# Transformer block chain with FFN, several attention variants and per-layer gates

A Trainium2 kernel in Tile, and a series of changes to it. Each change is traced through the code, then its result is given.

The kernel keeps the residual stream as eight `[128, 512]` fp32 tiles and runs a chain of norms, FFNs and attention stages over it. Operands and streamed weights are split into a `hi` and a `lo` F32R part, so that matmuls on TensorE keep close to fp32 accuracy. A Python event heap decides the order in which the code is written: `ev` queues an evacuation step, `pe` advances a model clock, and `need` pops events until a `Pr` is done. Attention stages interleave their steps with a `filler` generator that prepares later projections. Tile derives semaphores and slots from the written order, with 3 `mm`, 2 `sc`, 2 `tp` and 1 `av` PSUM tiles.

## The inputs

The reference program's inputs, by name, type and shape:

~~~text
x: float32 [1, 512, 1024]
mem: float32 [1, 256, 1024]
ffn1_norm: float32 [1, 1024]
ffn1_w_gate: float32 [1, 1024, 2816]
ffn1_w_up: float32 [1, 1024, 2816]
ffn1_w_down: float32 [1, 2816, 1024]
mix_norm: float32 [1, 1024]
w_in: float32 [1, 1024, 3072]
ret_out_norm: float32 [1, 4, 128]
diff_lq1: float32 [1, 64]
diff_lk1: float32 [1, 64]
diff_lq2: float32 [1, 64]
diff_lk2: float32 [1, 64]
diff_out_norm: float32 [1, 4, 128]
w_out: float32 [1, 1024, 1024]
xattn_norm: float32 [1, 1024]
mem_norm: float32 [1, 1024]
xattn_wq: float32 [1, 1024, 1024]
xattn_wkv: float32 [1, 1024, 2048]
xattn_wo: float32 [1, 1024, 1024]
ffn2_norm: float32 [1, 1024]
ffn2_w_gate: float32 [1, 1024, 2816]
ffn2_w_up: float32 [1, 1024, 2816]
ffn2_w_down: float32 [1, 2816, 1024]
final_norm: float32 [1024]
p_2: float32 [2, 1, 512, 256]
norm_g_2: float32 [2, 1024]
na_w_in_2: float32 [1, 1024, 4096]
na_rpb_2: float32 [1, 16, 15, 31]
na_w_out_2: float32 [1, 1024, 1024]
mla_w_in_2: float32 [1, 1024, 1696]
mla_q_norm_2: float32 [1, 384]
mla_w_qb_2: float32 [1, 384, 1536]
mla_kv_norm_2: float32 [1, 256]
mla_w_kvb_2: float32 [1, 256, 2048]
mla_w_out_2: float32 [1, 1024, 1024]
ple_norm_2: float32 [2, 1024]
ple_w_gate_2: float32 [2, 1024, 1024]
ple_w_proj_2: float32 [2, 256, 1024]
final_norm_2: float32 [1024]
~~~

## The kernel

This version passes the check below. Parts that the changes do not touch are left out, as marked.

~~~python
import heapq
import math
from contextlib import ExitStack
import numpy as np
import concourse.bass as bass
import concourse.tile as tile
from concourse import mybir
F32 = mybir.dt.float32
F32R = mybir.dt.float32r
AF = mybir.ActivationFunctionType
OP = mybir.AluOpType
AX = mybir.AxisListType
PSUM = bass.MemoryType.PSUM
P = 128
S = 512
D = 1024
KT = D // P
NM = 256
FF = 2816
FT = FF // P
EPS = 1e-6
NEG = -1e30
NAH = 16
NA_SPANS = ((0, 256, 0), (0, 384, 256), (128, 512, 256), (256, 512, 640))
NA_W = 896
LAMBDA_INIT = 0.8 - 0.6 * math.exp(0.0)
GAINS = ("ffn1_norm", "mix_norm", "xattn_norm", "mem_norm", "ffn2_norm", "final_norm",
         "na_norm", "ple0", "mla_norm", "ple1", "final_norm_2")
def b32(ap):
    return ap.bitcast(F32)
class Pr:
    def __init__(self, done=False):
        self.done = done
class Act:
    def __init__(self, hi, lo, pr=None):
        self.hi, self.lo, self.pr = hi, lo, pr
class Rows:
    def __init__(self, rbtag=None):
        self.rs = self.rb = None
        self.rbtag = rbtag
class Norm(Rows):
    def __init__(self, b, gain, which, slack=(4.0, 1.5)):
        super().__init__()
        self.slack = slack
        self.b, self.which = b, which
        self.g = b.gains[gain]
        self.acts = [Act(None, None, Pr()) for _ in range(KT)]
        self.pr = Pr()
        self.acc = None
        self.k = 0
    def add(self, x, k, delay):
        b, nc = self.b, self.b.nc
        self.k += 1
        if self.which:
            a = self.acts[k]
            def hi():
                t = b.act(self.which, k)
                a.hi, a.lo = t.hi, t.lo
                b.split(a.hi, a.lo, x, 0.0, self.g[:, k:k + 1], a.pr)
            b.ev(delay, hi)
        def sq():
            if k == 0:
                self.acc = b.nrm.tile([P, 512], F32, tag="acc", name=b.nm("acc"), bufs=1)
                nc.scalar.activation(self.acc, x, AF.Square)
                return
            t = b.nrm.tile([P, 512], F32, tag="sq", name=b.nm("sq"), bufs=2)
            nc.scalar.activation(t, x, AF.Square)
            b.ev(0.75, lambda: add(t))
        def add(t):
            (nc.vector if k == KT - 1 else nc.gpsimd).tensor_tensor(self.acc, self.acc, t, OP.add)
            if k == KT - 1:
                b.ev(0.75, lambda: b.rstd_chain(self.acc, 4, D, self, self.pr, self.slack))
        b.ev(delay + (0.75 if self.which else 0.0), sq)
class Builder:
    PSB = {"mm": 3, "sc": 2, "tp": 2, "av": 1}
    def __init__(self, nc, tc, dr, plan):
        self.nc, self.tc, self.dr, self.plan = nc, tc, dr, plan
        self.asked, self.specs, self.woff = [], [], 0
        self.loaded, self.ready, self.wi = {}, {}, 0
        self.uid = 0
        self.clock = 0.0
        self.in_event = None
        self.heap, self.seq = [], 0
        self.filler = None
        self.bufs = {}
    def nm(self, s):
        self.uid += 1
        return f"{s}_{self.uid}"
    def now(self):
        return self.clock if self.in_event is None else self.in_event
    def ev(self, delay, fn, pr=None):
        pr = pr or Pr()
        self.seq += 1
        heapq.heappush(self.heap, (self.now() + delay, self.seq, fn, pr))
        return pr
    def pop(self):
        t, _, fn, pr = heapq.heappop(self.heap)
        old, self.in_event = self.in_event, t if self.in_event is None else max(t, self.in_event)
        fn()
        pr.done = True
        self.in_event = old
    def pe(self, us):
        self.clock += us
        while self.heap and self.heap[0][0] <= self.clock:
            self.pop()
    def need(self, *prs):
        for pr in prs:
            while pr is not None and not pr.done:
                t = self.heap[0][0]
                self.pop()
                if self.in_event is None:
                    self.clock = max(self.clock, t)
# ... lines 113 to 117 left out
    def fill(self, us):
        end = self.clock + us
        while self.filler is not None and self.clock < end:
            if next(self.filler, "end") in ("end", "blocked"):
                return
    def tmp(self, shape=(P, 512), dtype=F32, tag="t", bufs=None):
        return self.tp.tile(list(shape), dtype, tag=tag, name=self.nm(tag), bufs=bufs or self.bufs.get(tag, 2))
    def ps(self, tag="mm"):
        return self.psp.tile([P, 512], F32, tag=tag, name=self.nm(tag), bufs=self.PSB[tag])
    def act(self, which, k):
        hi = self.ap.tile([P, 512], F32R, tag=f"{which}h{k}", name=self.nm(which + "h"), bufs=1)
        lo = self.ap.tile([P, 512], F32R, tag=f"{which}l{k}", name=self.nm(which + "l"), bufs=1)
        return Act(hi, lo)
    def wload(self, i):
        if i in self.loaded:
            return
        pieces = self.plan[i]
        n = sum(len(c) for _, _, c in pieces)
        self.specs.append((self.woff, n, pieces))
        raw = self.wp.tile([P, 1024], F32, tag="raw", name=self.nm("raw"), bufs=self.RAW)
        src = self.dr["wts"][self.woff:self.woff + P * n].rearrange("(p n) -> p n", p=P)
        self.woff += P * n
        self.nc.sync.dma_start(raw[:, :n], src)
        self.loaded[i] = raw, n
    RAW, WSPLIT = 2, 3
    def wsplit(self, i):
        if i in self.ready:
            return
        raw, n = self.loaded[i]
        hi = self.wp.tile([P, 1024], F32R, tag="whi", name=self.nm("whi"), bufs=self.WSPLIT)
        lo = self.wp.tile([P, 1024], F32R, tag="wlo", name=self.nm("wlo"), bufs=self.WSPLIT)
        self.nc.scalar.activation(hi[:, :n], raw[:, :n], AF.Copy)
        pr = self.ev(0.3 + n / 1200, lambda: self.nc.vector.tensor_tensor(lo[:, :n], raw[:, :n], b32(hi[:, :n]),
                                                                         OP.subtract))
        self.ready[i] = Act(hi, lo, pr)
    def wget(self, pieces):
        i = self.wi
        self.wi += 1
        self.asked.append(pieces)
        if self.plan is None:
            self.plan = []
# ... lines 159 to 172 left out
    def wcol(self, name, m, k0=0, nk=KT):
        cols = range(m * P, (m + 1) * P) if isinstance(m, int) else m
        return [(name, (k0 + k) * P, cols) for k in range(nk)]
# ... lines 176 to 190 left out
    def rstd_chain(self, acc, nt, d, out, pr, slack=(0.6, 0.6)):
# ... lines 192 to 199 left out
        def b():
            st["v"] = v = self.sm.tile([P, 4], F32, tag="rv", name=self.nm("rv"), bufs=2)
            nc.vector.tensor_scalar(v[:, :nt], st["ps"][:, :nt], 1.0 / d, EPS, OP.mult, OP.add)
            self.ev(0.25, c)
        def c():
            out.rs = rs = self.sm.tile([P, 4], F32, tag="rs", name=self.nm("rs"), bufs=4)
# ... lines 206 to 217 left out
    def rbtile(self, out):
        if out.rbtag:
            return self.tmp(tag=out.rbtag)
        return self.nrm.tile([P, 512], F32, tag="rb", name=self.nm("rb"), bufs=1)
    def gemm_list(self, items, acts, nk=KT, late=0):
# ... lines 223 to 242 left out
        for pieces, evac in rest:
# ... lines 244 to 246 left out
            evac(ps)
    def gate(self, cond):
        while not cond():
            self.blocked = None
            yield "blocked"
    def available(self, pr):
        self.blocked = pr
        return pr is None or pr.done
    def proj(self, name, ys, xt, nxt, k0=0, nk=KT, scale=None):
        nc = self.nc
        def item(m):
            def evac(ps):
                def add():
                    if scale is None:
                        nc.vector.tensor_tensor(xt[m], xt[m], ps, OP.add)
                    else:
                        nc.vector.scalar_tensor_tensor(xt[m], ps, scale, xt[m], OP.mult, OP.add)
                    if nxt is not None:
                        nxt.add(xt[m], m, 0.75)
                self.ev(0.1, add)
            return self.wcol(name, m, k0, nk), evac
        return self.gemm_list([item(m) for m in range(KT)], ys, nk, late=1)
    def vproj(self, name, cols, acts, ntok, dst, nk=KT, w=None):
# ... lines 270 to 274 left out
        for i in range(ntok):
# ... lines 276 to 289 left out
            dst(i, o)
    def split(self, hi, lo, src, delay=0.1, scale=None, pr=None, n=512):
        nc = self.nc
        pr = pr or Pr()
        def first():
            if scale is None:
                nc.scalar.activation(hi, src, AF.Copy)
# ... lines 297 to 306 left out
    def softmax(self, sp, bias=None, tag="p0", after=None):
# ... lines 308 to 310 left out
        st = self.sm.tile([P, 4], F32, tag="st", name=self.nm("st"), bufs=4)
# ... lines 312 to 337 left out
    def halves(self, t, hh, po, pr):
        nc = self.nc
        r = slice(64 * hh, 64 * hh + 64)
        o = slice(64 - 64 * hh, 128 - 64 * hh)
        def first():
            nc.scalar.activation(t[r, :], po[o, :], AF.Copy)
            self.ev(0.7, second, pr)
# ... lines 345 to 353 left out
    def silu(self, z, ps, n, pr):
        nc = self.nc
        def first():
            self.need(n.pr)
            nc.vector.scalar_tensor_tensor(z, ps, 0.5, n.rb, OP.mult, OP.mult)
            self.ev(0.75, second)
        def second():
            th = self.tmp()
            nc.scalar.activation(th, z, AF.Tanh)
            self.ev(0.75, lambda: nc.vector.scalar_tensor_tensor(z, th, 1.0, z, OP.add, OP.mult), pr)
        self.ev(0.1, first)
    def ffn(self, pre, n, xt, nxt):
        nc, tc = self.nc, self.tc
        with tc.tile_pool(name="ffp", bufs=1) as self.tp:
            self.bufs = {"t": 4}
            f0 = 0
            for gi, G in enumerate((8, 7, 7)):
                hs = [Act(None, None, Pr()) for _ in range(G)]
                def gate(j, st):
                    def evac(ps):
                        def e1():
                            self.need(n.pr)
                            st[j] = g = self.tmp()
                            nc.vector.tensor_tensor(g, ps, n.rb, OP.mult)
                            self.ev(0.75, lambda: nc.scalar.activation(g, g, AF.Silu))
                        self.ev(0.1, e1)
                    return self.wcol(pre + "_w_gate", f0 + j), evac
                def up(j, st):
                    def evac(ps):
                        def e1():
                            self.need(n.pr)
                            u = st[j, "u"] = self.tmp()
                            nc.vector.tensor_tensor(u, ps, n.rb, OP.mult)
                            self.ev(0.75, e2)
                        def e2():
                            g, u = st.pop(j), st.pop((j, "u"))
                            nc.vector.tensor_tensor(u, u, g, OP.mult)
                            a = self.act("y", j)
                            hs[j].hi, hs[j].lo = a.hi, a.lo
                            self.split(a.hi, a.lo, u, 0.75, pr=hs[j].pr)
                        self.ev(0.1, e1)
                    return self.wcol(pre + "_w_up", f0 + j), evac
                st = {}
                items = [x for j in range(G) for x in (gate(j, st), up(j, st))]
                self.run(self.gemm_list(items, n.acts, late=1 if gi == 0 else 0))
                self.run(self.proj(pre + "_w_down", hs, xt, nxt if gi == 2 else None, f0, G, 0.5))
                f0 += G
            self.settle(nxt)
    def mix(self, n, xt, nxt):
        nc, tc = self.nc, self.tc
        with tc.tile_pool(name="mixp", bufs=1) as mp:
# ... lines 405 to 407 left out
            cs = mp.tile([P, 2, 512], F32, name="rcs")
            dma(cs, self.dr["rcs"])
            perm = mp.tile([P, P], F32, name="perm32")
# ... lines 411 to 415 left out
            cm = mp.tile([P, 512], F32, name="cm")
            dma(cm, self.dr["cmask"])
            rg_ = mp.tile([P, 4], F32, name="rgain")
            dma(rg_, self.dr["rgain"])
            dg = mp.tile([P, 4], F32, name="dgain")
            dma(dg, self.dr["dgain"])
            lq = mp.tile([P, 4, 64], F32, name="lq")
            dma(lq, self.dr["lq"])
            lam = mp.tile([P, 4], F32, name="lam")
# ... lines 425 to 437 left out
            R = {}
# ... lines 439 to 444 left out
            def g_v(key, c0):
                vh = mp.tile([P, 4, 256], F32R, tag="vh", name=self.nm("vh"), bufs=2)
                vl = mp.tile([P, 4, 256], F32R, tag="vl", name=self.nm("vl"), bufs=2)
                prs = []
                def dst(i, ps):
                    self.need(n.pr)
                    prs.append(self.split(vh[:, i, :], vl[:, i, :], ps, 0.1, n.rs[:, i:i + 1], n=256))
                yield from self.vproj("w_in", range(c0, c0 + 256), acts, 4, dst)
                R[key] = vh, vl, prs
            def g_qk(m, evac, late=False):
                return self.gemm_list([(self.wcol("w_in", m), evac)], acts)
            def fin(t, tag, delay, key):
                hi = mp.tile([P, 512], F32R, tag=tag + "h", name=self.nm(tag), bufs=2)
                lo = mp.tile([P, 512], F32R, tag=tag + "l", name=self.nm(tag), bufs=2)
                R[key][0].append(Act(hi, lo))
                self.split(hi, lo, t, delay, pr=R[key][1])
            def evac_r(tag, key):
                R[key] = [], Pr()
                def evac(ps):
                    def e1():
                        self.need(n.pr)
                        t = self.tmp()
                        nc.vector.tensor_tensor(t, ps, n.rb, OP.mult)
                        self.ev(0.8, lambda: e2(t))
                    def e2(t):
                        pr = self.ps("tp")
                        nc.tensor.matmul(pr, perm, t, start=True, stop=True)
                        self.clock += 0.86
                        nc.gpsimd.tensor_tensor(self.t2(t), t, cs[:, 0, :], OP.mult)
                        self.ev(1.0, lambda: e3(t, pr))
                    def e3(t, pr):
                        a = self.tmp()
                        nc.vector.tensor_tensor(a, pr, cs[:, 1, :], OP.mult)
                        self.ev(0.75, lambda: e4(t, a))
                    def e4(t, a):
                        nc.vector.tensor_tensor(a, self.t2(t), a, OP.add)
                        fin(a, tag, 0.75, key)
                    self.ev(0.1, e1)
                return evac
            def evac_d(tag, key):
                R[key] = [], Pr()
                def evac(ps):
                    def e1():
                        self.need(n.pr)
                        t = self.tmp()
                        nc.vector.tensor_tensor(t, ps, n.rb, OP.mult)
                        fin(t, tag, 0.75, key)
                    self.ev(0.1, e1)
                return evac
            def g_gate(h):
                def evac(ps):
                    pr = Pr()
                    s = self.tmp(tag="sg")
                    R[f"g{h}"] = s, pr
                    self.silu(s, ps, n, pr)
# ... lines 500 to 509 left out
            def prep():
                yield from self.gemm_list([(self.wcol("w_in", 0), evac_r("q", "q0")),
                                           (self.wcol("w_in", 2), evac_r("k", "k0"))], acts, late=1)
                yield from g_v("rv0", 512)
                yield from g_mark("r0")
                yield from g_gate(0)
                yield from g_v("rv1", 768)
                yield from g_qk(1, evac_r("q", "q1"))
                yield from g_qk(3, evac_r("k", "k1"))
                yield from g_gate(1)
                yield from g_mark("r1")
                yield from g_gate(2)
                yield from g_v("dv0", 2560)
                yield from g_qk(12, evac_d("q", "dq0"))
                yield from g_qk(16, evac_d("k", "dk0"))
                yield from g_mark("d0")
                yield from g_gate(3)
                yield from g_qk(13, evac_d("q", "dq1"))
                yield from g_qk(17, evac_d("k", "dk1"))
                yield from g_mark("d1")
                yield from g_v("dv1", 2816)
                yield from g_qk(14, evac_d("q", "dq2"))
                yield from g_qk(18, evac_d("k", "dk2"))
                yield from g_mark("d2")
                yield from g_qk(15, evac_d("q", "dq3"))
                yield from g_qk(19, evac_d("k", "dk3"))
                yield from g_mark("d3")
                yield from self.proj("w_out", ys, xt, nxt)
            self.filler = prep()
            require("r0")
            lam_()
            def head_norm(po, done):
                nz = Rows("hrb")
                pr = Pr()
# ... lines 544 to 556 left out
            A, PO = {}, {}
            def ret_s(h, j):
# ... lines 559 to 569 left out
                if j % 2 == 0:
                    A[h, j // 2] = (mp.tile([P, 4, 256], F32R, tag="pqh", name=self.nm("ah"), bufs=2),
                                    mp.tile([P, 4, 256], F32R, tag="pql", name=self.nm("al"), bufs=2))
# ... lines 573 to 581 left out
            def ret_av(h, j):
# ... lines 583 to 589 left out
                if j == 3:
                    def done(o, hrb):
                        s, prs_ = R.pop(f"g{h}")
                        self.need(prs_)
# ... lines 594 to 607 left out
            T, PT = {}, {}
            def dif_s(h, i):
# ... lines 610 to 618 left out
                st = self.sm.tile([P, 8], F32, tag="dst", name=self.nm("dst"), bufs=2)
# ... lines 620 to 649 left out
            def dif_t(h, i):
# ... lines 651 to 653 left out
                if b == 0:
                    PT[h, half] = (mp.tile([P, 4, 256], F32R, tag="pqh", name=self.nm("pth"), bufs=2),
                                   mp.tile([P, 4, 256], F32R, tag="pql", name=self.nm("ptl"), bufs=2), [])
# ... lines 657 to 664 left out
            def dif_av(h, half):
# ... lines 666 to 677 left out
                if half == 1:
                    def done(o, hrb):
                        nc.vector.scalar_tensor_tensor(o, o, dg[:, h:h + 1], hrb, OP.mult, OP.mult)
                        self.split(ys[4 + h].hi, ys[4 + h].lo, o, 0.75, pr=ys[4 + h].pr)
# ... lines 682 to 701 left out
    def xattn(self, n, mn, xt, nxt):
        nc, tc = self.nc, self.tc
        with tc.tile_pool(name="xap", bufs=1) as mp:
# ... lines 705 to 707 left out
            mt = mp.tile([P, KT, 2, NM], F32R, name="memr")
            acc = mp.tile([P, NM], F32, name="macc")
# ... lines 710 to 712 left out
            for k in range(KT):
                mem = mp.tile([P, NM], F32, tag="mem", name=self.nm("mem"), bufs=3)
# ... lines 715 to 731 left out
            KV, Q = {}, {}
            def g_kv(h):
                kh = mp.tile([P, 2, NM], F32R, tag="kh", name=self.nm("kh"), bufs=2)
                kl = mp.tile([P, 2, NM], F32R, tag="kl", name=self.nm("kl"), bufs=2)
                vh = mp.tile([P, 2, 256], F32R, tag="vh", name=self.nm("vh"), bufs=2)
                vl = mp.tile([P, 2, 256], F32R, tag="vl", name=self.nm("vl"), bufs=2)
# ... lines 738 to 756 left out
            def g_q(h, late=0):
                qh = mp.tile([P, 2, 512], F32R, tag="qh", name=self.nm("qh"), bufs=2)
                ql = mp.tile([P, 2, 512], F32R, tag="ql", name=self.nm("ql"), bufs=2)
                prs = []
                def item(m):
                    pr = Pr()
                    prs.append(pr)
                    def evac(ps):
                        def e1():
                            self.need(n.pr)
                            t = self.tmp()
                            nc.vector.scalar_tensor_tensor(t, ps, 1.0 / 16.0, n.rb, OP.mult, OP.mult)
                            self.split(qh[:, m, :], ql[:, m, :], t, 0.75, pr=pr)
                        self.ev(0.1, e1)
# ... lines 771 to 773 left out
            def prep():
                yield from g_kv(0)
                yield from g_kv(1)
                for h in range(4):
                    yield from g_q(h)
                    if 1 <= h < 3:
                        yield from g_kv(h + 1)
                yield from self.proj("xattn_wo", ys, xt, nxt)
            def require(d, h):
                while h not in d:
                    if next(self.filler) == "blocked":
                        self.need(self.blocked)
            self.filler = prep()
            steps = [(h, i) for h in range(4) for i in range(4)]
            T, PT = {}, {}
# ... lines 789 to 799 left out
            def t_(h, i):
# ... lines 801 to 803 left out
                if i == 0:
                    PT[h] = (mp.tile([P, 2, 512], F32R, tag="pth", name=self.nm("pth"), bufs=2),
                             mp.tile([P, 2, 512], F32R, tag="ptl", name=self.nm("ptl"), bufs=2), [])
# ... lines 807 to 813 left out
                if b == 1:
                    hi, lo, prs = PT[h]
                    c = slice(half * 256, half * 256 + 256)
                    prs.append(self.split(hi[:, :, c], lo[:, :, c], pt.rearrange("p (j q) -> p j q", q=256), 0.1))
            def av(h):
                hi, lo, prs = PT.pop(h)
                self.need(*prs)
# ... lines 821 to 838 left out
    def pproj(self, i, pp, mp):
        nc = self.nc
        pr = mp.tile([P, 2, 512], F32, name=self.nm("ppT"))
        nc.gpsimd.dma_start(pr, self.dr["pT"][i])
        prr = mp.tile([P, 2, 2, 512], F32R, name=self.nm("ppr"))
# ... lines 844 to 856 left out
    def final1(self, n, xt, x2, nxt, pp):
        nc, tc = self.nc, self.tc
        with tc.tile_pool(name="fnp", bufs=1) as mp:
# ... lines 860 to 874 left out
    def ple(self, i, n, xt, pp, nxt, pre=None):
        nc, tc = self.nc, self.tc
        with tc.tile_pool(name="plep", bufs=1) as mp:
            self.tp = mp
            self.bufs = {"t": 4}
            if pp is None:
                pp = [mp.tile([P, 512], F32, name=self.nm("pp")) for _ in range(KT)]
                self.run(self.pproj(i, pp, mp))
            def item(m):
                def evac(ps):
                    def e1():
                        self.need(n.pr)
                        t = self.tmp()
                        nc.vector.scalar_tensor_tensor(t, ps, 0.5, n.rb, OP.mult, OP.mult)
                        self.ev(0.75, lambda: e2(t))
                    def e2(t):
                        nc.scalar.activation(t, t, AF.Tanh)
                        self.ev(0.7, lambda: e3(t))
                    def e3(t):
                        nc.vector.scalar_tensor_tensor(t, t, 1.0, pp[m], OP.add, OP.mult)
                        nc.vector.tensor_tensor(xt[m], xt[m], t, OP.add)
                        nxt.add(xt[m], m, 1.4)
                    self.ev(0.1, e1)
# ... lines 898 to 903 left out
    def na(self, n, xt, nxt):
        nc, tc = self.nc, self.tc
        with tc.tile_pool(name="nap", bufs=1) as mp:
# ... lines 907 to 910 left out
            V, QK, Z, BT = {}, {}, {}, {}
            def g_v(g):
                v = [mp.tile([P, 512], F32R, tag=f"v{i}", name=self.nm("v"), bufs=2) for i in range(4)]
                v = [t.rearrange("p (h d) -> p h d", d=P) for t in v]
                prs = []
                def dst(i, ps):
                    self.need(n.pr)
                    a = ps.rearrange("p (h d) -> p h d", d=64)
                    prs.append(self.split(v[i][:, :, 0:64], v[i][:, :, 64:128], a, 0.1, n.rs[:, i:i + 1], n=256))
                c0 = 2 * D + g * 256
                yield from self.vproj("na_w_in", range(c0, c0 + 256), acts, 4, dst)
                V[g] = v, prs
            def g_qk(p, late=0):
                out = {}
                pr = [Pr(), Pr()]
                def item(c, tag, pr, scale):
                    def evac(ps):
                        def e1():
                            self.need(n.pr)
                            t = self.tmp()
                            nc.vector.scalar_tensor_tensor(t, ps, scale, n.rb, OP.mult, OP.mult)
                            hi = mp.tile([P, 512], F32R, tag=tag + "h", name=self.nm(tag), bufs=2)
                            lo = mp.tile([P, 512], F32R, tag=tag + "l", name=self.nm(tag), bufs=2)
                            out[tag] = hi, lo
                            self.split(hi, lo, t, 0.75, pr=pr)
                        self.ev(0.1, e1)
                    return self.wcol("na_w_in", c), evac
                yield from self.gemm_list([item(p, "q", pr[0], 0.125), item(8 + p, "k", pr[1], 1.0)], acts, late=late)
                QK[p] = out, pr
            def g_z(p):
                def evac(ps):
                    pr = Pr()
                    z = self.tmp(tag="z")
                    Z[p] = z, pr
                    self.silu(z, ps, n, pr)
                yield from self.gemm_list([(self.wcol("na_w_in", 24 + p), evac)], acts)
            def prep():
                yield from g_qk(0, late=1)
                yield from g_v(0)
                for p in range(8):
                    if p < 7:
                        yield from self.gate(lambda: at["s"] >= p)
                        yield from g_qk(p + 1)
                    yield from self.gate(lambda: at["av"] >= p - 1)
                    if p % 2 == 0:
                        yield from g_z(p)
                        yield from g_z(p + 1)
                    elif p < 7:
                        yield from g_v(p // 2 + 1)
                yield from self.proj("na_w_out", ys, xt, nxt)
            def require(d, h):
                while h not in d:
                    if next(self.filler) == "blocked":
                        self.need(self.blocked)
            self.filler = prep()
            steps = [(p, hh, i) for p in range(8) for hh in range(2) for i in range(4)]
            T, PT, PO, O = {}, {}, {}, {}
            at = {"s": -1, "av": -1}
            def bias(h):
                if h < NAH:
                    BT[h] = mp.tile([P, NA_W], F32, tag="bias", name=self.nm("bias"), bufs=2)
# ... lines 972 to 988 left out
            def t_(p, hh, i):
# ... lines 990 to 994 left out
                if b == 0:
                    PT[p, hh, half] = (mp.tile([P, 3, 256], F32R, tag="pth", name=self.nm("pth"), bufs=2),
                                       mp.tile([P, 3, 256], F32R, tag="ptl", name=self.nm("ptl"), bufs=2), [])
# ... lines 998 to 1007 left out
                prs.append(self.split(hi[:, j0:j0 + nj, c], lo[:, j0:j0 + nj, c], pv, 0.1, n=nj * P))
            def av(p, hh, half):
                hi, lo, prs = PT.pop((p, hh, half))
                v, prv = V[p // 2]
# ... lines 1012 to 1047 left out
    def mla(self, n, xt, nxt):
        nc, tc = self.nc, self.tc
        with tc.tile_pool(name="mlp", bufs=1) as mp:
# ... lines 1051 to 1054 left out
            perm = mp.tile([P, P], F32, name="perm16")
            dma(perm, self.dr["perm16"])
            cs = mp.tile([P, 2, 512], F32, name="mcs")
            dma(cs, self.dr["mcs"])
            qg = mp.tile([P, 3], F32, name="qg")
            dma(qg, self.dr["qg"])
            kg = mp.tile([P, 2], F32, name="kg")
# ... lines 1062 to 1064 left out
            def slot(i):
                return self.ap.tile([P, 512], F32R, tag=free[i], name=self.nm("s"), bufs=1)
            YS = {0: (0, 1), 1: (2, 3), 2: (4, 5), 3: (6, 7), 4: (8, 9), 5: (10, 11), 7: (12, 13)}
            VS = (12, 8, 12, 12)
            ys = [Act(None, None, Pr()) for _ in range(KT)]
            KS, QP, V, QK, Z = [], {}, {}, {}, {}
            lat = [[Act(None, None, Pr()) for _ in range(3)], [Act(None, None, Pr()) for _ in range(2)]]
            cq, ckv = lat
            def rope(t, nr, then, t2):
                def e1():
                    pr = self.ps("tp")
# ... lines 1076 to 1086 left out
            def g_lat(which, c0, nt, g, room, late=0):
                prs = [Pr() for _ in range(nt)]
                acc = None
                hl = mp.tile([P, nt, 2, 512], F32R, name=self.nm("lat"))
                nz = Rows("t")
                pr = Pr()
                def item(m):
                    def evac(ps):
                        def e1():
                            self.need(n.pr)
                            nc.vector.tensor_tensor(room[m], ps, n.rb, OP.mult)
                            self.ev(0.75, e2)
                        def e2():
                            nonlocal acc
                            if m == 0:
                                acc = self.nrm.tile([P, 512], F32, tag="acc", name=self.nm("lacc"), bufs=1)
                                nc.scalar.activation(acc, room[m], AF.Square)
                                prs[m].done = True
                                return
                            sq = self.tmp()
                            nc.scalar.activation(sq, room[m], AF.Square)
                            self.ev(0.7, lambda: e3(sq))
                        def e3(sq):
                            nc.vector.tensor_tensor(acc, acc, sq, OP.add)
                            prs[m].done = True
                            if m == nt - 1:
                                self.ev(0.75, lambda: self.rstd_chain(acc, 4, nt * P, nz, pr))
                                self.ev(4.0, e4)
                        def e4():
                            self.need(pr)
                            for q in range(nt):
                                def e5(q=q):
                                    nc.vector.tensor_tensor(room[q], room[q], nz.rb, OP.mult)
                                    a = lat[which][q]
                                    a.hi, a.lo = hl[:, q, 0, :], hl[:, q, 1, :]
                                    self.split(a.hi, a.lo, room[q], 0.75, g[:, q:q + 1], a.pr)
                                self.ev(0.7 * q, e5)
                        self.ev(0.1, e1)
                    return self.wcol("mla_w_in", c0 + m), evac
                yield from self.gemm_list([item(m) for m in range(nt)], acts, late=late)
            kpr = Pr()
            def g_kpe():
# ... lines 1129 to 1136 left out
                def e2():
                    kp = mp.tile([P, 4, 256], F32R, tag="pth", name=self.nm("kpe"), bufs=2)
                    kp = kp[:32].rearrange("p (a b) t -> p a (b t)", b=2)
                    pr = self.split(kp[:, 0, :], kp[:, 1, :], t[:32, :], 0.75)
                    def e3():
                        self.need(pr)
                        for s_ in range(2):
                            ks = mp.tile([96, 2, 512], F32R, name=self.nm("kslot"))
# ... lines 1145 to 1148 left out
            def g_qp(g4):
                pcols = [96 * (4 * g4 + hd) + 64 + e for hd in range(4) for e in range(32)]
                def evac(ps):
                    t, t2 = self.tmp(), self.tmp()
                    pr = Pr()
                    def e1():
                        nc.scalar.activation(t, ps, AF.Copy, scale=sc)
                        self.ev(0.8, lambda: rope(t, P, e2, t2))
                    def e2():
                        qp = mp.tile([P, 2, 512], F32R, tag="qp", name=self.nm("qp"), bufs=1)
                        QP[g4] = qp, pr
                        self.split(qp[:, 0, :], qp[:, 1, :], t, 0.75, pr=pr)
                    self.ev(0.1, e1)
                    QP[g4] = None, pr
                return self.gemm_list([([("mla_w_qb", k * P, pcols) for k in range(3)], evac)], cq, 3)
            def g_v(g4):
                v = [slot(VS[g4] + i).rearrange("p (h d) -> p h d", d=P) for i in range(4)]
                vcols = [128 * (4 * g4 + hd) + 64 + e for hd in range(4) for e in range(64)]
                prs = []
                def dst(i, ps):
                    a = ps.rearrange("p (h d) -> p h d", d=64)
                    prs.append(self.split(v[i][:, :, 0:64], v[i][:, :, 64:128], a, 0.1, n=256))
                yield from self.vproj("mla_w_kvb", vcols, ckv, 4, dst, 2)
                V[g4] = v, prs
            def g_qk(p):
                qcols = [96 * (2 * p + hd) + e for hd in range(2) for e in range(64)]
                kcols = [128 * (2 * p + hd) + e for hd in range(2) for e in range(64)]
                w = self.wget([("mla_w_qb", k * P, qcols) for k in range(3)]
                              + [("mla_w_kvb", k * P, kcols) for k in range(2)])
                pq = self.ps()
                yield from self.gemm(pq, w, 0, cq, 3)
                qt = mp.tile([P, 2, 512], F32R, tag="qt", name=self.nm("qt"), bufs=1)
                pr1 = self.split(qt[:, 0, :], qt[:, 1, :], pq, 0.1, sc)
                pk = self.ps()
                yield from self.gemm(pk, w, 384, ckv, 2)
                kt = mp.tile([P, 2, 512], F32R, tag="kt", name=self.nm("kt"), bufs=1)
                pr2 = self.split(kt[:, 0, :], kt[:, 1, :], pk, 0.1)
                QK[p] = qt, kt, pr1, pr2
            def g_z(p):
                def evac(ps):
                    pr = Pr()
                    if p in (2, 3):
                        z = self.ap.tile([P, 512], F32, tag=free[4 + p], name=self.nm("z"), bufs=1)
                    else:
                        z = self.tmp(tag="z")
                    Z[p] = z, pr
                    self.silu(z, ps, n, pr)
                return self.gemm_list([(self.wcol("mla_w_in", range(672 + p * P, 672 + p * P + P)), evac)], acts)
            def prep():
                two = mp.tile([P, 4, 256], F32, tag="ptl", name=self.nm("room"), bufs=2)
                two = two.rearrange("p (a b) t -> p a (b t)", b=2)
                yield from g_lat(0, 0, 3, qg, [self.tmp(tag="p0") for _ in range(3)], late=1)
                yield from g_lat(1, 3, 2, kg, [two[:, 0, :], two[:, 1, :]])
                yield from g_kpe()
                yield from g_z(0)
                yield from g_z(1)
                yield from g_qp(0)
                yield from g_qk(0)
                yield from g_v(0)
                yield from self.gate(lambda: at["s"] >= 0)
                yield from g_qk(1)
                yield from g_v(1)
                yield from g_z(2)
                for p in range(1, 7):
                    yield from self.gate(lambda: at["s"] >= p)
                    if p % 2 == 1:
                        yield from g_qp(p // 2 + 1)
                    yield from g_qk(p + 1)
                    if p == 1:
                        yield from g_z(3)
                    yield from self.gate(lambda: at["av"] >= p - 1)
                    if p == 2:
                        yield from g_v(2)
                        yield from g_z(4)
                    if p >= 4:
                        yield from g_z(p + 1)
                yield from self.proj("mla_w_out", ys, xt, nxt)
            def require(d, h):
                while h not in d:
                    if next(self.filler) == "blocked":
                        self.need(self.blocked)
            self.filler = prep()
            steps = [(p, hh, i) for p in range(8) for hh in range(2) for i in range(4)]
            T, PT, PO, O, QS = {}, {}, {}, {}, {}
            at = {"s": -1, "av": -1}
            def place(p, hh):
                if p > 7:
                    return
                require(QP, p // 2)
                require(QK, p)
                qt, kt, pr1, pr2 = QK[p]
                self.need(QP[p // 2][1], pr1, pr2, kpr)
                qp = QP[p // 2][0]
                j = (p % 2) * 2 + hh
                r = slice(64 * hh, 64 * hh + 64)
                qs = QS[p, hh] = mp.tile([96, 2, 512], F32R, tag="qs", name=self.nm("qs"), bufs=2)
                self.move(KS[hh][0:64, :, :], kt[r, :, :])
                self.move(qs[0:64, :, :], qt[r, :, :])
                self.move(qs[64:96, :, :], qp[32 * j:32 * j + 32, :, :])
            def s(p, hh, i):
                at["s"] = p
                qs, ks = QS[p, hh], KS[hh]
                sp = self.ps("sc")
                t = slice(i * P, (i + 1) * P)
                self.mm3(sp, qs[:, 0, t], qs[:, 1, t], ks[:, 0, :], ks[:, 1, :], True, True)
                T[p, hh, i] = self.softmax(sp)
                if i == 3:
                    if hh == 1:
                        at["s"] = p + 1
                    place(p + 1, hh)
            def t_(p, hh, i):
                out, pr = T.pop((p, hh, i))
                self.need(pr)
                half, b = divmod(i, 2)
                if b == 0:
                    PT[p, hh, half] = (mp.tile([P, 4, 256], F32R, tag="pth", name=self.nm("pth"), bufs=2),
                                       mp.tile([P, 4, 256], F32R, tag="ptl", name=self.nm("ptl"), bufs=2), [])
# ... lines 1266 to 1273 left out
            def av(p, hh, half):
# ... lines 1275 to 1290 left out
                if half == 1:
# ... lines 1292 to 1295 left out
                    if hh == 1:
                        require(Z, p)
                        z, prz = Z.pop(p)
                        if p == 6:
                            a = mp.tile([P, 2, 512], F32R, tag="qt", name=self.nm("y6"), bufs=1)
                            ys[p].hi, ys[p].lo = a[:, 0, :], a[:, 1, :]
                        else:
                            ys[p].hi, ys[p].lo = [slot(i) for i in YS[p]]
                        at["av"] = p
                        self.gated(o, z, ys[p], prz, *prs)
            g_v3 = iter(())
            place(0, 0)
# ... lines 1308 to 1322 left out
            self.finish()
    def move(self, dst, src):
        self.nc.sync.dma_start(b32(dst), b32(src))
    def final2(self, n, xt):
        nc, tc = self.nc, self.tc
        with tc.tile_pool(name="f2p", bufs=1) as mp:
# ... lines 1329 to 1334 left out
    def build(self):
        nc, tc, dr = self.nc, self.tc, self.dr
        with tc.tile_pool(name="cst", bufs=1) as cst, \
                tc.tile_pool(name="sm", bufs=1) as self.sm, \
                tc.tile_pool(name="act", bufs=1) as self.ap, \
                tc.tile_pool(name="nrm", bufs=1) as self.nrm, \
                tc.tile_pool(name="wp", bufs=1) as self.wp, \
                tc.tile_pool(name="psp", bufs=1, space=PSUM) as self.psp:
            ga = cst.tile([P, len(GAINS), KT], F32, name="gains")
            nc.scalar.dma_start(ga, dr["gains"])
            self.gains = {n: ga[:, i, :] for i, n in enumerate(GAINS)}
            self.ident = cst.tile([P, P], F32, name="ident")
            nc.gpsimd.dma_start(self.ident, dr["ident"])
            self.ones = cst.tile([P, 1], F32, name="ones")
            nc.vector.memset(self.ones, 1.0)
            self.mhalf = cst.tile([P, 4], F32, name="mhalf")
            nc.vector.memset(self.mhalf, -0.5)
            with ExitStack() as right:
                with tc.tile_pool(name="res", bufs=1) as res:
                    xt = [res.tile([P, 512], F32, name=f"x{k}") for k in range(KT)]
                    for k in range(KT):
                        nc.scalar.dma_start(xt[k], dr["xT"][k * P:(k + 1) * P, :])
                    n = Norm(self, "ffn1_norm", "x", (12.0, 1.5))
                    for k in range(KT):
                        n.add(xt[k], k, 0.01 * k)
                    n1 = Norm(self, "mix_norm", "x")
                    self.ffn("ffn1", n, xt, n1)
                    n2 = Norm(self, "xattn_norm", "x")
                    self.mix(n1, xt, n2)
                    n3 = Norm(self, "ffn2_norm", "x")
                    self.xattn(n2, None, xt, n3)
                    nf = Norm(self, "final_norm", None, (0.6, 0.6))
                    self.ffn("ffn2", n3, xt, nf)
                    res2 = right.enter_context(tc.tile_pool(name="res2", bufs=1, side="right"))
                    x2 = [res2.tile([P, 512], F32, name=f"x2{k}") for k in range(KT)]
                    ppp = tc.tile_pool(name="ppp", bufs=1, side="right")
                    ppool = ppp.__enter__()
                    pp = [ppool.tile([P, 512], F32, name=f"pp{k}") for k in range(KT)]
# ... lines 1373 to 1384 left out
LT, LA = 2, 4
FILL = {"ret": 3.0, "dif": 3.0, "xat": 1.6, "xav": 0.6, "na": 2.6,
# ... lines 1387 to 1424 left out
SHAPES = {"xT": (D, S), "memT": (P, KT, NM), "pT": (2, P, 2, S), "gains": (P, len(GAINS), KT), "ident": (P, P),
# ... lines 1426 to 1430 left out
def build_program(stop_after=None):
    import concourse.bacc as bacc
    def emit(plan):
        nc = bacc.Bacc("TRN2", target_bir_lowering=False, num_devices=1)
        dr = {n: nc.dram_tensor(f"in_{n}", s, F32, kind="ExternalInput").ap() for n, s in SHAPES.items()}
        dr["wts"] = nc.dram_tensor("in_wts", (WEIGHTS_ELEMS,), F32, kind="ExternalInput").ap()
        dr["out"] = nc.dram_tensor("out_0", OUT_SHAPE, F32, kind="ExternalOutput").ap()
# ... lines 1438 to 1452 left out
OUT_SHAPE = (D, S)
WEIGHTS_ELEMS = (2 * 3 * D * FF + D * 3072 + D * D + 4 * D * D + D * 4 * D + D * D + D * 1696 + 384 * 1536
                 + 256 * 2048 + D * D + 2 * D * D + 2 * 256 * D)
def pack(inputs, specs):
    I = {k: np.asarray(v) for k, v in inputs.items()}
    first = {"w_out": "w_out", "w_in": "w_in"}
    W = {}
# ... lines 1460 to 1507 left out
~~~

## The check

Each version is built for the chip and then run in the instruction-level simulator with its race detector on. The run must end, and the outputs must be finite and agree with the reference within bounds. A version can fail by a data race (a PSUM bank conflict among them), a semaphore race, a deadlock, NaN or inf, wrong values, a read of memory that it has not written, or a refusal by the build. The simulator fills memory that was never written with NaN and refuses most reads of bytes that still belong to an earlier tile. Tile gives a tile its slot at its first write; tiles of one tag take their slots in the order in which the code first writes them, while other ready work may be reordered; a deadlock over slots is found when the kernel is built.

## Change 1, to the kernel above

~~~diff
--- before.py
+++ after.py
@@ -48,7 +48,7 @@
         self.pr = Pr()
         self.acc = None
         self.k = 0
-    def add(self, x, k, delay):
+    def add(self, x, k, delay, later=0.0):
         b, nc = self.b, self.b.nc
         self.k += 1
         if self.which:
@@ -70,7 +70,7 @@
             (nc.vector if k == KT - 1 else nc.gpsimd).tensor_tensor(self.acc, self.acc, t, OP.add)
             if k == KT - 1:
                 b.ev(0.75, lambda: b.rstd_chain(self.acc, 4, D, self, self.pr, self.slack))
-        b.ev(delay + (0.75 if self.which else 0.0), sq)
+        b.ev(delay + later + (0.75 if self.which else 0.0), sq)
 class Builder:
     PSB = {"mm": 3, "sc": 2, "tp": 2, "av": 1}
     def __init__(self, nc, tc, dr, plan):
@@ -137,8 +137,12 @@
         raw = self.wp.tile([P, 1024], F32, tag="raw", name=self.nm("raw"), bufs=self.RAW)
         src = self.dr["wts"][self.woff:self.woff + P * n].rearrange("(p n) -> p n", p=P)
         self.woff += P * n
-        self.nc.sync.dma_start(raw[:, :n], src)
+        for c in self.halved(i, n):
+            self.nc.sync.dma_start(raw[:, c], src[:, c])
         self.loaded[i] = raw, n
+    @staticmethod
+    def halved(i, n):
+        return (slice(0, n // 2), slice(n // 2, n)) if i == 0 else (slice(0, n),)
     RAW, WSPLIT = 2, 3
     def wsplit(self, i):
         if i in self.ready:
@@ -146,9 +150,10 @@
         raw, n = self.loaded[i]
         hi = self.wp.tile([P, 1024], F32R, tag="whi", name=self.nm("whi"), bufs=self.WSPLIT)
         lo = self.wp.tile([P, 1024], F32R, tag="wlo", name=self.nm("wlo"), bufs=self.WSPLIT)
-        self.nc.scalar.activation(hi[:, :n], raw[:, :n], AF.Copy)
-        pr = self.ev(0.3 + n / 1200, lambda: self.nc.vector.tensor_tensor(lo[:, :n], raw[:, :n], b32(hi[:, :n]),
-                                                                         OP.subtract))
+        for c in self.halved(i, n):
+            self.nc.scalar.activation(hi[:, c], raw[:, c], AF.Copy)
+            pr = self.ev(0.3 + n / 1200, lambda c=c: self.nc.vector.tensor_tensor(lo[:, c], raw[:, c], b32(hi[:, c]),
+                                                                                OP.subtract))
         self.ready[i] = Act(hi, lo, pr)
     def wget(self, pieces):
         i = self.wi
@@ -1340,23 +1345,26 @@
                 tc.tile_pool(name="nrm", bufs=1) as self.nrm, \
                 tc.tile_pool(name="wp", bufs=1) as self.wp, \
                 tc.tile_pool(name="psp", bufs=1, space=PSUM) as self.psp:
+            if self.plan:
+                self.wload(0)
             ga = cst.tile([P, len(GAINS), KT], F32, name="gains")
             nc.scalar.dma_start(ga, dr["gains"])
             self.gains = {n: ga[:, i, :] for i, n in enumerate(GAINS)}
-            self.ident = cst.tile([P, P], F32, name="ident")
-            nc.gpsimd.dma_start(self.ident, dr["ident"])
-            self.ones = cst.tile([P, 1], F32, name="ones")
+            c = cst.tile([P, 8], F32, name="small")
+            self.ones, self.mhalf, first = c[:, 0:1], c[:, 1:5], c[:, 5:6]
             nc.vector.memset(self.ones, 1.0)
-            self.mhalf = cst.tile([P, 4], F32, name="mhalf")
             nc.vector.memset(self.mhalf, -0.5)
+            nc.scalar.activation(first, self.ones, AF.Silu)
             with ExitStack() as right:
                 with tc.tile_pool(name="res", bufs=1) as res:
                     xt = [res.tile([P, 512], F32, name=f"x{k}") for k in range(KT)]
                     for k in range(KT):
-                        nc.scalar.dma_start(xt[k], dr["xT"][k * P:(k + 1) * P, :])
-                    n = Norm(self, "ffn1_norm", "x", (12.0, 1.5))
+                        nc.sync.dma_start(xt[k], dr["xT"][k * P:(k + 1) * P, :])
+                    self.ident = cst.tile([P, P], F32, name="ident")
+                    nc.gpsimd.dma_start(self.ident, dr["ident"])
+                    n = Norm(self, "ffn1_norm", "x", (16.0, 4.0))
                     for k in range(KT):
-                        n.add(xt[k], k, 0.01 * k)
+                        n.add(xt[k], k, 0.01 * k, 3.0)
                     n1 = Norm(self, "mix_norm", "x")
                     self.ffn("ffn1", n, xt, n1)
                     n2 = Norm(self, "xattn_norm", "x")
~~~

The change hoists the first weight load, halves it and its split, moves the `xT` loads to the sync queue, merges small constants, adds an early `AF.Silu`, and delays the first norm's squares. Two things are to be checked: whether the `Pr` kept by `wsplit` implies both halves of `lo` are written, and whether the delayed `sq` events still let `rstd_chain` finish before `n.rb` is read.

`halved(0, 1024)` gives columns 0 to 511 and 512 to 1023. `wsplit` queues one subtract per half from the same `now()` with the same delay, `0.3 + n / 1200`, so the heap orders the two by `seq`, first half first. `pr` is the event of the second half, and `pop` sets `done` after `fn()`. When it is done, both subtracts are written, and `c=c` binds each its own slice. The hoisted `wload(0)` takes offset 0 in `specs`, and later calls return at `if i in self.loaded`.

The squares are queued at 3.75 to 3.82 and the adds 0.75 later. `sq` has two slots, so square 3 waits for add 1. That add runs on GpSimd and needs only `acc` and square 1, both earlier, so no circle forms. The last add queues `rstd_chain` with `self.pr`. Each gate and up evacuation in `ffn` calls `self.need(n.pr)` before it reads `n.rb`, and `need` pops events whatever their time. In the merged constant tile, columns 0, 1 to 4 and 5 are disjoint.

Verdict: it passes the check.

Result: the version passed the check.

## Change 2, on top of change 1

~~~diff
--- before.py
+++ after.py
@@ -48,7 +48,7 @@
         self.pr = Pr()
         self.acc = None
         self.k = 0
-    def add(self, x, k, delay, later=0.0):
+    def add(self, x, k, delay):
         b, nc = self.b, self.b.nc
         self.k += 1
         if self.which:
@@ -70,7 +70,7 @@
             (nc.vector if k == KT - 1 else nc.gpsimd).tensor_tensor(self.acc, self.acc, t, OP.add)
             if k == KT - 1:
                 b.ev(0.75, lambda: b.rstd_chain(self.acc, 4, D, self, self.pr, self.slack))
-        b.ev(delay + later + (0.75 if self.which else 0.0), sq)
+        b.ev(delay + (0.75 if self.which else 0.0), sq)
 class Builder:
     PSB = {"mm": 3, "sc": 2, "tp": 2, "av": 1}
     def __init__(self, nc, tc, dr, plan):
@@ -1364,7 +1364,7 @@
                     nc.gpsimd.dma_start(self.ident, dr["ident"])
                     n = Norm(self, "ffn1_norm", "x", (16.0, 4.0))
                     for k in range(KT):
-                        n.add(xt[k], k, 0.01 * k, 3.0)
+                        n.add(xt[k], k, 0.01 * k)
                     n1 = Norm(self, "mix_norm", "x")
                     self.ffn("ffn1", n, xt, n1)
                     n2 = Norm(self, "xattn_norm", "x")
~~~

The change removes the `later` argument of `Norm.add`, so the first norm's squares are queued 3.0 earlier, right after the splits of `xt`. Two things are to be checked: whether the `acc` and `sq` tiles are still written and read in an order their `bufs` allow, and whether `n.rs` and `n.rb` are written before any evacuation reads them.

With `later` gone, `sq` for block `k` is queued at `0.01 * k` plus 0.75, that is 0.75 to 0.82, and the adds at 1.51 to 1.57. Block 0 writes `acc` directly; blocks 1 to 7 each write an `sq` tile with `bufs=2`. Square `k` from 3 on waits for add `k - 2`, which is written later in the code. That add needs `acc`, square `k - 2` and the add before it, and none of these waits for square `k`. Adds 1 to 6 run on GpSimd and add 7 on VectorE, so a waiting square on ScalarE does not stand in front of them. `acc` has one slot, and the next `Norm` writes its own only when `proj` calls `nxt.add` in group `gi == 2`.

Add 7 queues `rstd_chain` at 2.32 with `self.pr`. The first readers are `e1` in `gate` and in `up`, and both call `self.need(n.pr)` before they use `n.rb`. `need` pops the heap until that `Pr` is done, so the earlier squares only bring the same events forward. `ffn` reads no `n.rs`.

Verdict: it passes the check.

Result: the version passed the check.

## Change 3, on top of change 1

~~~diff
--- before.py
+++ after.py
@@ -31,6 +31,7 @@
 class Pr:
     def __init__(self, done=False):
         self.done = done
+        self.then = []
 class Act:
     def __init__(self, hi, lo, pr=None):
         self.hi, self.lo, self.pr = hi, lo, pr
@@ -82,6 +83,7 @@
         self.in_event = None
         self.heap, self.seq = [], 0
         self.filler = None
+        self.parked, self.parked_on = 0, None
         self.bufs = {}
     def nm(self, s):
         self.uid += 1
@@ -98,7 +100,18 @@
         old, self.in_event = self.in_event, t if self.in_event is None else max(t, self.in_event)
         fn()
         pr.done = True
+        then, pr.then = pr.then, []
+        for f in then:
+            self.parked -= 1
+            f()
         self.in_event = old
+    def when(self, pr, fn):
+        if pr.done:
+            self.ev(0.1, fn)
+        else:
+            pr.then.append(fn)
+            self.parked += 1
+            self.parked_on = pr
     def pe(self, us):
         self.clock += us
         while self.heap and self.heap[0][0] <= self.clock:
@@ -123,6 +136,8 @@
     def tmp(self, shape=(P, 512), dtype=F32, tag="t", bufs=None):
         return self.tp.tile(list(shape), dtype, tag=tag, name=self.nm(tag), bufs=bufs or self.bufs.get(tag, 2))
     def ps(self, tag="mm"):
+        if tag == "mm" and self.parked >= self.PSB["mm"]:
+            self.need(self.parked_on)
         return self.psp.tile([P, 512], F32, tag=tag, name=self.nm(tag), bufs=self.PSB[tag])
     def act(self, which, k):
         hi = self.ap.tile([P, 512], F32R, tag=f"{which}h{k}", name=self.nm(which + "h"), bufs=1)
@@ -359,14 +374,13 @@
     def silu(self, z, ps, n, pr):
         nc = self.nc
         def first():
-            self.need(n.pr)
             nc.vector.scalar_tensor_tensor(z, ps, 0.5, n.rb, OP.mult, OP.mult)
             self.ev(0.75, second)
         def second():
             th = self.tmp()
             nc.scalar.activation(th, z, AF.Tanh)
             self.ev(0.75, lambda: nc.vector.scalar_tensor_tensor(z, th, 1.0, z, OP.add, OP.mult), pr)
-        self.ev(0.1, first)
+        self.when(n.pr, first)
     def ffn(self, pre, n, xt, nxt):
         nc, tc = self.nc, self.tc
         with tc.tile_pool(name="ffp", bufs=1) as self.tp:
@@ -377,11 +391,10 @@
                 def gate(j, st):
                     def evac(ps):
                         def e1():
-                            self.need(n.pr)
                             st[j] = g = self.tmp()
                             nc.vector.tensor_tensor(g, ps, n.rb, OP.mult)
                             self.ev(0.75, lambda: nc.scalar.activation(g, g, AF.Silu))
-                        self.ev(0.1, e1)
+                        self.when(n.pr, e1)
                     return self.wcol(pre + "_w_gate", f0 + j), evac
                 def up(j, st):
                     def evac(ps):
@@ -1126,7 +1139,7 @@
                                     a.hi, a.lo = hl[:, q, 0, :], hl[:, q, 1, :]
                                     self.split(a.hi, a.lo, room[q], 0.75, g[:, q:q + 1], a.pr)
                                 self.ev(0.7 * q, e5)
-                        self.ev(0.1, e1)
+                        self.when(n.pr, e1)
                     return self.wcol("mla_w_in", c0 + m), evac
                 yield from self.gemm_list([item(m) for m in range(nt)], acts, late=late)
             kpr = Pr()
@@ -1359,6 +1372,8 @@
                 with tc.tile_pool(name="res", bufs=1) as res:
                     xt = [res.tile([P, 512], F32, name=f"x{k}") for k in range(KT)]
                     for k in range(KT):
+                        if k == 6 and self.plan:
+                            self.wload(1)
                         nc.sync.dma_start(xt[k], dr["xT"][k * P:(k + 1) * P, :])
                     self.ident = cst.tile([P, P], F32, name="ident")
                     nc.gpsimd.dma_start(self.ident, dr["ident"])
~~~

The change parks the evacuations of `silu`, the FFN gate and `g_lat` on `n.pr` through `when`, makes `ps` wait at three parked callbacks, and loads weight block 1 among the `xT` loads. Two things are to be checked: whether each `mm` tile's parked reader is issued before `ps` reuses its slot, and whether `st[j]` is set and activated before `up`'s `e2` pops it.

`PSB["mm"]` is 3. A parked callback is the pending reader of one `mm` tile, and `ps` calls `self.need(self.parked_on)` when `parked` reaches 3, so these readers are written before a fourth tile is asked for. In `ffn` only `gate(0)` parks, because `up(0)` forces `n.pr`. The slots hold.

`up`'s `e1` still runs by `self.ev(0.1, e1)`, at some time t, and calls `self.need(n.pr)`. The first norm has slack `(16.0, 4.0)`, so its `Pr` is still open there and completes in a nested `pop` at a later time T. That `pop` sets `in_event` to T and runs the parked gate callback: `st[0]` is set, and the `AF.Silu` is queued at T + 0.75. Then `in_event` goes back to t, and `up` queues `e2` at t + 0.75.

The heap yields `e2` first. It pops `g`, which holds only `ps` times `n.rb`, and multiplies `u` by it. The `AF.Silu` follows with no reader. Tile keeps this written order, so nothing races, but `hs[0]` carries a gate without its activation.

Verdict: it gives wrong values.

Result: the version gave wrong values.

~~~text
output 0 (1, 512, 1024): relative error 1.378e+00 (under 2e-2 is asked for); farthest at (0, 133, 45): -3.3496439456939697 for 3.4056713581085205
~~~
